# A change to a kernel

A Trainium2 kernel in raw Bass. Each change is traced through the code before it is run; then its result is given, and at the end why.

## The inputs

From the reference program:

~~~python
D_MODEL = 1024
BATCH = 1
SEQ = 512
DEPTH = 2
MLA_HEADS = 8
MLA_Q_LORA = 256
MLA_KV_LORA = 128
MLA_NOPE = 64
MLA_ROPE = 32
MLA_V = 64
DIFF_HEADS = 8
DIFF_HEAD_DIM = 32
DIFF_ROT = DIFF_HEAD_DIM // 4
DIFF_QK = DIFF_HEADS * 2 * DIFF_HEAD_DIM
DIFF_V = DIFF_HEADS * 2 * DIFF_HEAD_DIM
SSM_GROUP = 16
SSM_GROUPS = 32
SSM_WIDTH = SSM_GROUP * SSM_GROUPS
SSM_STATE = 64
N_BRANCH = 3
IN_WIDTH = MLA_Q_LORA + MLA_KV_LORA + MLA_ROPE + 2 * DIFF_QK + DIFF_V + SSM_WIDTH + N_BRANCH * D_MODEL
ROPE_THETA = 500000.0
Q_BLOCK = 128
N_EXPERTS = 32
N_GROUPS = 8
EXPERTS_PER_GROUP = N_EXPERTS // N_GROUPS
TOP_K = 2
EXPERT_FF = 512
MOE_BLOCK = 128
DN_ALPHA = (2 * DEPTH) ** 0.25
DN_BETA = (8 * DEPTH) ** -0.25
LN_EPS = 1e-5
RMS_EPS = 1e-6
kernel_name = "hybrid_mla_diff_s5_moe_deepnorm"
~~~

The reference program's inputs, by name, type and shape:

~~~text
x: float32 [1, 512, 1024]
positions: int32 [1, 512]
w_in: float32 [2, 1024, 5536]
b_gate: float32 [2, 3, 1024]
mla_q_norm: float32 [2, 256]
mla_w_uq: float32 [2, 256, 768]
mla_kv_norm: float32 [2, 128]
mla_w_ukv: float32 [2, 128, 1024]
mla_w_out: float32 [2, 512, 1024]
diff_lambda: float32 [2, 4, 32]
diff_subln: float32 [2, 64]
diff_w_out: float32 [2, 512, 1024]
ssm_a_re: float32 [2, 32, 64]
ssm_a_im: float32 [2, 32, 64]
ssm_log_dt: float32 [2, 32]
ssm_b_re: float32 [2, 32, 64, 16]
ssm_b_im: float32 [2, 32, 64, 16]
ssm_c_re: float32 [2, 32, 16, 64]
ssm_c_im: float32 [2, 32, 16, 64]
ssm_d: float32 [2, 512]
ssm_w_glu: float32 [2, 512, 2048]
w_o: float32 [2, 1024, 1024]
ln_gain: float32 [2, 2, 1024]
ln_bias: float32 [2, 2, 1024]
router_w: float32 [1024, 32]
router_bias: float32 [32]
moe_w_gate: float32 [2, 32, 1024, 512]
moe_w_up: float32 [2, 32, 1024, 512]
moe_w_down: float32 [2, 32, 512, 1024]
~~~

## The kernel

This version passes the check below. Parts that the changes do not touch are left out, as marked.

~~~python
import math
from contextlib import ExitStack
import numpy as np
import concourse.bass as bass
from concourse import mybir
F32 = mybir.dt.float32
I32 = mybir.dt.int32
U32 = mybir.dt.uint32
ALU = mybir.AluOpType
ACT = mybir.ActivationFunctionType
AXX = mybir.AxisListType.X
P = 128
BANK = 512
DEPTH = 2
SEQ = 512
# ... lines 16 to 26 left out
SSM_W, GROUP, GROUPS, STATES = 512, 16, 32, 64
OFF_GATE = OFF_SSM + SSM_W
STILES = GROUPS * STATES // P
FINE = 32
COARSE = SEQ // FINE
DOUBLINGS = 10
# ... lines 33 to 42 left out
FAR = 4096.0
ROUND = 12582912.0
TWO_PI = 2 * math.pi
# ... lines 46 to 53 left out
for _k, _w in CONST_W.items():
# ... lines 55 to 77 left out
    return c
def layer_table():
    li = np.array([0.8 - 0.6 * math.exp(-0.3 * l) for l in range(DEPTH)])
# ... lines 81 to 94 stand in the diff
    y_ready=(0, 1, 0, 0, 0, 0), g_used=(0, 4, 0, 0, 0, 0),
    gate_room=(2, 8, 0, 0, 0, 0),
    merged_ready=(0, 0, 0, 12, 0, 0),
    ln_var=(0, 0, 0, 0, 4, 4), ln_root=(0, 0, 0, 0, 4, 4), ln_ready=(0, 0, 0, 0, 4, 4),
)
for _b in range(7):
    RAISED[f"full{_b}"] = RAISED[f"b{_b}"]
    RAISED[f"free{_b}"] = RAISED[f"b{_b}"]
RAISED["free7"] = RAISED["b7"]
def at(name, phase, n, step=0):
    v = n
    for k, (ph, steps) in enumerate(STEPS.items()):
# ... lines 107 to 113 stand in the diff
    return b, {4: BASE4, 5: BASE5, 6: BASE6}[b][hh] + u
class Chain:
    def __init__(self, eng, sem):
        self.eng, self.sem, self.n = eng, sem, 0
    def reset(self):
        self.eng.sem_clear(self.sem)
        self.n = 0
    def add(self, ins):
        ins.then_inc(self.sem, 1)
        self.n += 1
        return ins
    def wait(self):
        if self.n:
            self.eng.wait_ge(self.sem, self.n)
    def then(self, ins):
        self.add(ins)
        self.wait()
def build(nc, t_in, consts, layer_consts, out):
    ctx = ExitStack()
    sb = ctx.enter_context(nc.sbuf_tensor("sb", [P, 53100], F32))
    psum = ctx.enter_context(nc.psum_tensor("psum", [P, 8, BANK], F32))
# ... lines 135 to 158 left out
    def const(name):
        return cst[:, CONST_AT[name]:CONST_AT[name] + CONST_W[name]]
    ident, ones = const("ident"), const("ones")
    xT = kept.take(KD, SEQ)
    uT = kept.take(4, SEQ)
# ... lines 164 to 186 left out
    a_re, a_im, dt_, inv_a = (a1.take(STILES) for _ in range(4))
    radius, phi = a1.take(STILES), a1.take(STILES)
    bbar = a1.take(2, STILES, GROUP)
    c_nat = a1.take(2, 4, STATES)
# ... lines 191 to 203 left out
    sm = a2.take(16, STILES)
# ... lines 205 to 208 left out
    q_h, k_h, v_h = a3.take(TT, 96), a3.take(TT, 96), a3.take(TT, 64)
# ... lines 210 to 212 left out
    p1, p2, pT = (a3.take(P * TT * (TT + 1) // 2) for _ in range(3))
# ... lines 214 to 223 left out
    pads = Area(x_at + 2048, x_at + 4096).take(4, 512)
    bT, cT = a3.take(2, 512), a3.take(2, 4, 32)
    rot = a3.take(2, 2, SEQ)
    rtm = a3.take(2, SEQ)
    bu = a3.take(2, 2, SEQ)
# ... lines 229 to 266 left out
    def sem(name):
        sems[name] = ctx.enter_context(nc.semaphore(name))
        return sems[name]
    setup_in = sem("setup_in")
    setup_ang = sem("setup_ang")
    setup_trig = sem("setup_trig")
    setup_zero = sem("setup_zero")
    layer_first = sem("layer_first").num
    full = [sem(f"full{b}") for b in range(8)]
    free = [sem(f"free{b}") for b in range(8)]
    L = {n: sem(n) for n in RAISED if n[0:4] not in ("full", "free") and not (n[0] == "b" and n[1:].isdigit())}
    small_in, wssm_in, wmla_in, wuq_in = sem("small_in"), sem("wssm_in"), sem("wmla_in"), sem("wuq_in")
    wd_in = [sem(f"wd_in{i}") for i in range(2)]
    x_saved, wo_in, x_back, ln_in, ln2_in, y_in_s = (sem(n) for n in ("x_saved", "wo_in", "x_back", "ln_in", "ln2_in", "y_in_s"))
# ... lines 281 to 288 stand in the diff
    pass_first = sem("pass_first").num
    STAGES = ("idx", "x0", "x1", "gate", "up", "h", "y0", "y1")
    efull = {b: sem(f"efull_{b}") for b in STAGES}
    efree = {b: sem(f"efree_{b}") for b in STAGES}
    ebank = {b: k for k, b in enumerate(STAGES)}
    sel_ready, he_ready, silu_ready, rows_ready = sem("sel_ready"), sem("he_ready"), sem("silu_ready"), sem("rows_ready")
    eg_in, eu_in, ed_in = ([sem(f"{n}_in{i}") for i in range(2)] for n in ("eg", "eu", "ed"))
    pass_last = sem("pass_last").num
    gathered = [sem(f"gathered{i}") for i in range(2)]
    scattered = [sem(f"scattered{i}") for i in range(2)]
    arr = {n: sem(f"arrive_{n}") for n in ("layer", "moe", "pass", "passed", "end")}
    go = {n: sem(f"go_{n}") for n in ("layer", "moe", "pass", "passed", "end")}
    tick = sem("tick")
    chains = {n: sem(f"chain_{n}") for n in ("pe", "act", "dve", "pool")}
    out_done = sem("out_done")
# ... lines 304 to 307 left out
    def host(sp, name, clears, start=True):
# ... lines 309 to 314 left out
    def claim(pe, b, phase, u, step=0):
        v = at(f"free{b}", phase, u, step)
        if not (isinstance(v, int) and v == 0):
            pe.wait_ge(free[b], v)
    def filled(eng, b, phase, u, step=0):
        eng.wait_ge(full[b], at(f"full{b}", phase, u + 1, step))
    def emptied(eng, b, phase, u, step=0):
        eng.wait_ge(free[b], at(f"free{b}", phase, u + 1, step))
# ... lines 323 to 327 left out
    S3 = lambda v, *shape: v.to_broadcast(list(shape))
# ... lines 329 to 331 left out
    def _(sp):
# ... lines 333 to 338 left out
        with sp.Fori(0, DEPTH) as l:
# ... lines 340 to 358 left out
            for dst, src in loads:
                sp.dma_start(dst, src).then_inc(small_in, 16)
# ... lines 361 to 368 left out
            def load_gate(b):
                sp.dma_start(gw, rows(wl[:, bass.ds(b * GATE_W + OFF_GATE, GATE_W)])).then_inc(gw_in, 16)
                sp.dma_start(gb[0:1, :], b_gate_flat[bass.ds(l, 1), bass.ds(b * GATE_W, GATE_W)]).then_inc(gw_in, 16)
            def serve_heads(c, par, last):
                sp.wait_ge(wd_in[par], 48 * (c // 2 + 1))
                sp.sem_inc(L["wd_ready"], 1)
                for hh in range(2):
                    for t in range(TT):
                        b, u = gate_at(hh, t)
                        emptied(sp, b, "heads", u, c)
                        sp.dma_start(gates_d[t * P:(t + 1) * P, bass.ds(c * 2 * GATE_W + hh * GATE_W, GATE_W)], gout[:, t % 2, :]).then_inc(gates_saved, 16)
                        if hh == 1 and t == 0 and not last:
                            load_diff(c + 2, par)
                        if t == TT - 1 and not (last and par == 1 and hh == 1):
                            load_gate(2 * c + hh + 1)
                        sp.wait_ge(gates_saved, c * 128 + 16 * (4 * hh + t + 1))
# ... lines 385 to 391 stand in the diff
                sp.sem_inc(L["gate_room"], 1)
            for c in range(4):
                serve_heads(c, c % 2, c >= 2)
            def load_branch(i, n):
                w2 = [rows(t_in["mla_w_out"][l]), rows(t_in["diff_w_out"][l]), rows(t_in["ssm_w_glu"][l])][i]
                if n:
                    filled(sp, 3, "merge", 2 * i + 1, 0)
# ... lines 399 to 401 left out
            sp.wait_ge(L["gelu_done"], at("gelu_done", "join", 1))
# ... lines 403 to 462 left out
    def _(pe):
        ch = Chain(pe, chains["pe"])
        pe.wait_ge(setup_in, 80)
        with pe.Fori(0, DEPTH) as l:
            meet(pe, "layer")
            def transpose_x(phase, u):
                for k in range(KD):
# ... lines 470 to 472 left out
                    mm.then_inc(full[k], 1)
            transpose_x("front", 0)
            pe.wait_ge(wssm_in, 16)
            for c in range(4):
# ... lines 477 to 481 left out
                mm.then_inc(full[c], 1)
            pe.wait_ge(wmla_in, 16)
            for t in range(TT):
                for k in range(KD):
                    mm = pe.matmul(psum[:, 4 + t, 0:MLA_COLS], xT[:, k, t * P:(t + 1) * P], w_mla[:, k, :], start=(k == 0), stop=(k == KD - 1))
                mm.then_inc(full[4 + t], 1)
            pe.wait_ge(L["lora_ready"], 1)
            for j in range(3):
                claim(pe, j, "front", 2)
                for t in range(TT):
                    mm = pe.transpose(psum[:, j, t * P:(t + 1) * P], lora[:, t, j * P:(j + 1) * P], ident)
                mm.then_inc(full[j], 1)
            for j in range(3):
                emptied(pe, j, "front", 2)
# ... lines 496 to 510 stand in the diff
                            mm = pe.matmul(psum[:, 4, t * 96:(t + 1) * 96], loraT[:, k, t * P:(t + 1) * P],
                                           uq[:, k, bass.ds(h * 96, 96)], start=(k == 0), stop=(k == 1))
                    mm.then_inc(full[4], 1)
                    claim(pe, 5, "heads", u5, c)
                    for t in range(TT):
                        mm = pe.matmul(psum[:, 5, t * P:(t + 1) * P], loraT[:, 2, t * P:(t + 1) * P],
                                       ukv[:, bass.ds(h * P, P)], start=True, stop=True)
                    mm.then_inc(full[5], 1)
                    if hh == 0:
                        pe.wait_ge(L["wd_ready"], at("wd_ready", "heads", 1, c))
                    for i, b in enumerate((6, 4)):
# ... lines 522 to 527 left out
                        mm.then_inc(full[b], 1)
                    pe.wait_ge(L["q_ready"], at("q_ready", "heads", hh + 1, c))
# ... lines 530 to 532 left out
                    mm.then_inc(full[5], 1)
                    pe.wait_ge(L["kv_ready"], at("kv_ready", "heads", hh + 1, c))
# ... lines 535 to 537 left out
                    mm.then_inc(full[6], 1)
                    def scores(q, k, u):
                        for t in range(TT):
                            claim(pe, t, "heads", us + u, c)
                            pe.matmul(psum[:, t, 0:(t + 1) * P], q[:, t * P:(t + 1) * P], k[:, 0:(t + 1) * P],
                                      start=True, stop=True).then_inc(full[t], 1)
                    def gate_tile(t):
# ... lines 545 to 551 left out
                        pe.matmul(dst, ones[0:1, :], gb[0:1, :], start=False, stop=True).then_inc(full[b], 1)
                    def attend(p, v, first4, first5, last6, ready):
                        for t in range(TT):
                            b, u = (4, first4 + t // 2) if t % 2 == 0 else (5, first5 + t // 2)
                            ready(t)
                            claim(pe, b, "heads", u, c)
                            for kb in range(t + 1):
                                mm = pe.transpose(psum[:, b, kb * P:(kb + 1) * P], causal_part(p, t, kb * P, (kb + 1) * P), ident)
                            mm.then_inc(full[b], 1)
                        claim(pe, 6, "heads", last6, c)
                        for t in range(TT):
                            b, u = (4, first4 + t // 2) if t % 2 == 0 else (5, first5 + t // 2)
                            emptied(pe, b, "heads", u, c)
                            for kb in range(t + 1):
                                mm = pe.matmul(psum[:, 6, t * 64:(t + 1) * 64], causal_part(pT, t, kb * P, (kb + 1) * P), v(kb),
                                               start=(kb == 0), stop=(kb == t))
                        mm.then_inc(full[6], 1)
# ... lines 569 to 574 stand in the diff
                        pe.sem_inc(tick, 1)
# ... lines 576 to 592 stand in the diff
                    gate_tile(1)
                    scores(dqT[32:64, :], dkT[32:64, :], 2)
                    def c_products(j):
                        tile = 2 * hh + j
                        pe.wait_ge(L["h_ready"], at("h_ready", "heads", tile + 1, c))
                        if tile == 0:
                            claim(pe, 7, "heads", 0, c)
# ... lines 600 to 606 left out
                    attend(p1, lambda kb: d_h[:, kb, 128:192], u4 + 6, u5 + 7, u6 + 8,
                           lambda t: pe.wait_ge(L["mix_ready"], at("mix_ready", "heads", 4 * hh + t + 1, c)))
                    c_products(1)
                pe.wait_ge(L["oa_ready"], at("oa_ready", "heads", 2, c))
# ... lines 611 to 613 left out
                mm.then_inc(full[4], 1)
            for i in range(4):
                claim(pe, i, "join", 0)
                for t in range(TT):
                    pe.wait_ge(L["ob_ready"], at("ob_ready", "join", t + 1))
                    mm = pe.transpose(psum[:, i, t * P:(t + 1) * P], ob_tok[:, t, 2 * i:2 * i + 2, :].rearrange("p a b -> p (a b)"), ident)
                mm.then_inc(full[i], 1)
# ... lines 621 to 623 left out
            pe.wait_ge(L["gelu_done"], at("gelu_done", "join", 1))
            with pe.Fori(0, 2) as n:
                for i in range(3):
# ... lines 627 to 629 left out
                    for t in range(TT):
                        tok = slice(t * P, (t + 1) * P)
                        b, u = t % 2, 2 * i + t // 2
                        src = (oaT, obT, yT)[i]
                        if i == 2:
# ... lines 635 to 637 left out
                            mm.then_inc(full[4 + b], 1)
# ... lines 639 to 641 left out
                        mm.then_inc(full[2 + b], 1)
            for k in range(KD):
# ... lines 644 to 647 left out
                mm.then_inc(full[k], 1)
# ... lines 649 to 651 left out
            for t in range(TT):
                for n in range(2):
# ... lines 654 to 656 left out
                    mm.then_inc(full[b], 1)
            for k in range(KD):
# ... lines 659 to 662 left out
                mm.then_inc(full[k], 1)
# ... lines 664 to 668 left out
            mm.then_inc(full[0], 1)
# ... lines 670 to 674 left out
            mm.then_inc(full[1], 1)
# ... lines 676 to 734 left out
    def _(act):
        ch = Chain(act, chains["act"])
        copy = lambda o, i: act.copy(o, i)
# ... lines 738 to 740 left out
        with act.Fori(0, DEPTH) as l:
            meet(act, "layer")
            ch.reset()
            for k in range(0, KD, 2):
                filled(act, k, "front", 0)
                copy(xT[:, k, :], psum[:, k, :]).then_inc(free[k], 1)
            act.wait_ge(small_in, 224)
            act.activation(dt_, dt_, ACT.Exp).then_inc(dt_ready, 1)
            act.wait_ge(lam_ready, 1)
            act.activation(lam[:, 0:2], lam[:, 2:4], ACT.Exp).then_inc(lam_exp, 1)
            for c in range(4):
                filled(act, c, "front", 1)
                copy(uT[:, c, :], psum[:, c, :]).then_inc(free[c], 1)
# ... lines 754 to 761 left out
            act.wait_ge(ang_ready, 1)
            for an, tab in ((ang, fine), (angc, coarse)):
                flat = tab.rearrange("p s a b -> p s (a b)")
                ch.add(act.activation(an[:, 1], an[:, 0], ACT.Abs))
                ch.wait()
                ch.add(act.activation(flat[:, 1], an[:, 0], ACT.Sin, scale=TWO_PI))
                ch.add(act.activation(flat[:, 0], an[:, 1], ACT.Sin, bias=half_pi, scale=-TWO_PI))
            act.drain().then_inc(trig_ready, 1)
            for j in range(3):
                filled(act, j, "front", 2)
                copy(loraT[:, j, :], psum[:, j, :]).then_inc(free[j], 1)
# ... lines 773 to 789 stand in the diff
                        act.wait_ge(krope_ready, 1)
                    ch.add(copy(k_h[:, :, 0:NOPE], kv[:, :, 0:NOPE]))
                    ch.add(copy(k_h[:, :, NOPE:96], krope))
                    copy(v_h, kv[:, :, NOPE:P]).then_inc(free[5], 1)
                    act.drain().then_inc(L["kv_ready"], 1)
                    for i, b in enumerate((6, 4)):
# ... lines 796 to 810 stand in the diff
                            act.activation(causal_part(p, t), psum[:, t, 0:(t + 1) * P], ACT.Exp, bias=soft[:, n, t:t + 1],
                                           scale=scale, accum_out=soft[:, 3 + n, t:t + 1]).then_inc(free[t], 1)
                    def take_p(b, u, t):
                        filled(act, b, "heads", u, c)
                        copy(causal_part(pT, t), psum[:, b, 0:(t + 1) * P]).then_inc(free[b], 1)
                    def take_gate(t):
                        b, u = gate_at(hh, t)
# ... lines 818 to 835 stand in the diff
                act.wait_ge(x_saved, 16)
                copy(oaT[:, bass.ds(c, 1), :].rearrange("p a n -> p (a n)"), psum[:, 4, :]).then_inc(free[4], 1)
            ch.reset()
            act.wait_ge(L["rms_mean"], at("rms_mean", "join", 1))
            act.activation(ms_b, ms_b, ACT.Sqrt).then_inc(L["rms_root"], 1)
            act.wait_ge(L["y_ready"], at("y_ready", "join", 0))
# ... lines 842 to 852 left out
            for k in range(0, KD, 2):
                filled(act, k, "tail", 0)
                copy(xT[:, k, :], psum[:, k, :]).then_inc(free[k], 1)
            roots(ln_st, "tail")
            for k in range(0, KD, 2):
                filled(act, k, "tail", 2)
                copy(xT[:, k, :], psum[:, k, :]).then_inc(free[k], 1)
# ... lines 860 to 863 left out
            with act.Fori(0, PASSES) as ps:
                with act.If(most_chosen > ps * SLOTS):
                    meet(act, "pass")
                    def take_x(q):
                        act.wait_ge(efull["x0"], q + 1)
                        copy(xgT[:, 0:4, :].rearrange("p a b -> p (a b)"), psum[:, ebank["x0"], :]).then_inc(efree["x0"], 1)
                    take_x(0)
                    with act.Fori(0, PAIRS // 2) as two:
                        for par in range(2):
# ... lines 873 to 878 left out
                            copy(hT.rearrange("p a b -> p (a b)"), psum[:, ebank["h"], :]).then_inc(efree["h"], 1)
                            act.wait_ge(efull["y0"], q + 1)
                            act.wait_ge(scattered[par], two * 16 + 16)
                            copy(yb[par][:, 0:BANK], psum[:, ebank["y0"], :]).then_inc(efree["y0"], 1)
# ... lines 883 to 887 left out
    def _(v):
        ch = Chain(v, chains["dve"])
        tt, ts, stt = v.tensor_tensor, v.tensor_scalar, v.scalar_tensor_tensor
# ... lines 891 to 895 left out
        ch.then(stt(out=rope_ang[:, 0], in0=rope_ang[:, 1], scalar=-PI_HI, in1=rope_ang[:, 0], op0=ALU.mult, op1=ALU.add))
        ch.then(stt(out=rope_ang[:, 0], in0=rope_ang[:, 1], scalar=-PI_LO, in1=rope_ang[:, 0], op0=ALU.mult, op1=ALU.add))
# ... lines 898 to 900 left out
        v.memset(half_pi, math.pi / 2).then_inc(setup_ang, 1)
# ... lines 902 to 908 left out
        with v.Fori(0, DEPTH) as l:
            meet(v, "layer")
            ch.reset()
            for k in range(1, KD, 2):
                filled(v, k, "front", 0)
                v.tensor_copy(xT[:, k, :], psum[:, k, :]).then_inc(free[k], 1)
            v.wait_ge(small_in, 224)
            ch.then(tt(rtmp[:, 0, 0:2, :], lam_in[:, 0:4:2, :], lam_in[:, 1:4:2, :], ALU.mult))
            v.tensor_reduce(lam[:, 2:4], rtmp[:, 0, 0:2, :], AXX, ALU.add).then_inc(lam_ready, 1)
# ... lines 918 to 928 stand in the diff
            v.sem_inc(L["rms_mean"], 1)
            v.wait_ge(L["rms_root"], 1)
            ch.then(v.reciprocal(ssum, rrt))
# ... lines 932 to 940 left out
            ch.add(tt(krope[:, :, 0:16], rtmp[:, 0, :, 0:16], rtmp[:, 1, :, 16:32], ALU.subtract))
            ch.then(tt(krope[:, :, 16:32], rtmp[:, 0, :, 16:32], rtmp[:, 1, :, 0:16], ALU.add))
            v.sem_inc(krope_ready, 1)
# ... lines 944 to 950 stand in the diff
                    ch.add(v.tensor_copy(q_h[:, :, 0:NOPE], q[:, :, 0:NOPE]))
                    ch.add(tt(t0, q[:, :, NOPE:96], cc_a.rearrange("p t a b -> p t (a b)"), ALU.mult))
                    ch.then(tt(t1, q[:, :, NOPE:96], ss_a.rearrange("p t a b -> p t (a b)"), ALU.mult))
                    v.sem_inc(free[4], 1)
                    ch.add(tt(q_h[:, :, 64:80], t0[:, :, 0:16], t1[:, :, 16:32], ALU.subtract))
                    ch.then(tt(q_h[:, :, 80:96], t0[:, :, 16:32], t1[:, :, 0:16], ALU.add))
                    v.sem_inc(L["q_ready"], 1)
                    v.wait_ge(L["diff_copied"], at("diff_copied", "heads", hh + 1, c))
# ... lines 959 to 967 left out
                    def maxima(n, scale):
                        for t in range(TT):
                            filled(v, t, "heads", us + n, c)
                            d = psum[:, t, t * P:(t + 1) * P]
                            ch.add(tt(d, d, const("causal"), ALU.add))
                        ch.wait()
                        for t in range(TT):
                            ch.add(v.tensor_reduce(soft[:, 6 + n, t:t + 1], psum[:, t, 0:(t + 1) * P], AXX, ALU.max))
                        ch.wait()
                        ch.then(ts(soft[:, n, :], soft[:, 6 + n, :], -scale, None, ALU.mult))
                        v.sem_inc(L["max_ready"], 1)
# ... lines 979 to 985 stand in the diff
                        ch.add(tt(xab[:, 0], xab[:, 0], xab[:, 1], ALU.add))
                        ch.add(tt(bi, bi, cos, ALU.mult))
                        ch.then(tt(br, br, sin, ALU.mult))
                        ch.then(tt(bi, bi, br, ALU.subtract))
                        if tile > 0:
                            v.wait_ge(L["g_used"], at("g_used", "heads", tile, c))
                        r = S3(radius[:, bass.ds(4 * c + tile, 1)], P, SEQ)
                        for i in range(2):
                            ch.add(v.tensor_tensor_scan(gsc[:, i, :], r, (xab[:, 0], bi)[i], 0.0, ALU.mult, ALU.add))
                        ch.wait()
                        v.sem_inc(L["scan_ready"], 1)
                    maxima(0, SCALE_A)
                    filled(v, 5, "heads", u5 + 2, c)
                    v.tensor_copy(dkT[0:64, :], psum[0:64, 5, :]).then_inc(free[5], 1)
# ... lines 1000 to 1006 stand in the diff
                    v.sem_inc(L["oa_ready"], 1)
                    maxima(1, SCALE_B)
                    maxima(2, SCALE_B)
                    scans(1)
                    emptied(v, 3, "heads", us + 2, c)
                    ch.then(v.reciprocal(soft[:, 9:11, :], soft[:, 4:6, :]))
# ... lines 1013 to 1038 left out
            v.wait_ge(L["rms_root"], at("rms_root", "join", 1))
            ch.then(v.reciprocal(ms_b, ms_b))
            for t in range(TT):
                ch.then(tt(ob_tok[:, t], ob_tok[:, t], S3(ms_b[:, t, :].unsqueeze(2), P, HEADS, 64), ALU.mult))
                ch.then(tt(ob_tok[:, t], ob_tok[:, t], S3(subln.unsqueeze(1), P, HEADS, 64), ALU.mult))
# ... lines 1044 to 1049 stand in the diff
                for i in range(3):
                    for t in range(TT):
                        b, u = t % 2, 2 * i + t // 2
                        m = merged[:, t, bass.ds(n * BANK, BANK)]
                        gate = gates[:, t, bass.ds(n * BANK + i * D_MODEL, BANK)]
# ... lines 1055 to 1071 left out
            def layernorm(st, g, b, t, phase):
# ... lines 1073 to 1075 left out
                ch.wait()
# ... lines 1077 to 1107 left out
            a, b, c_, d = (E4(bs)[:, :, :, j] for j in range(4))
# ... lines 1109 to 1126 left out
            ch.wait()
# ... lines 1128 to 1157 left out
            with v.Fori(0, PASSES) as ps:
                with v.If(most_chosen > ps * SLOTS):
                    meet(v, "pass")
                    def select(q, par):
                        tt(sel[par], S3(slots_now.unsqueeze(1).unsqueeze(1), P, TT, 2, SLOTS),
                           S3(slot_of[:, :, bass.ds(2 * q, 2)].unsqueeze(3), P, TT, 2, SLOTS), ALU.is_equal).then_inc(sel_ready, 1)
                    def take_rows(q, par, column, rows_to):
                        for i in range(2):
                            half, at_ = slice(i * SLOTS, (i + 1) * SLOTS), 8 * par + 2 * i + column
                            ins = ts(rows_to[par][half, :], psum[half, ebank["idx"], at_:at_ + 1], FAR, None, ALU.add)
                            if i == 0:
                                ins.then_inc(tick, 1)
# ... lines 1170 to 1200 left out
            for t in range(TT):
# ... lines 1202 to 1204 left out
                ch.wait()
# ... lines 1206 to 1210 left out
    def _(g):
        ch = Chain(g, chains["pool"])
        tt, ts = g.tensor_tensor, g.tensor_scalar
        g.wait_ge(setup_in, 80)
        ch.then(ts(row_none[:], const("tok")[:, 0:1], FAR, None, ALU.add))
# ... lines 1216 to 1262 stand in the diff
                ch.then(ts(x1, x0, ROUND, None, ALU.add))
# ... lines 1264 to 1270 stand in the diff
            ch.then(tt(d, wr, a_im, ALU.mult))
            ch.add(tt(a, a, b, ALU.add))
            ch.then(tt(c_, c_, d, ALU.subtract))
            ch.add(tt(wr, a, inv_a, ALU.mult))
            ch.then(tt(wi, c_, inv_a, ALU.mult))
            qr, qi = (S3(w.unsqueeze(2), P, STILES, GROUP) for w in (wr, wi))
            ch.add(tt(btmp[:, 0], b_in[:, 0], qr, ALU.mult))
            ch.then(tt(btmp[:, 1], b_in[:, 1], qi, ALU.mult))
            ch.then(tt(bbar[:, 0], btmp[:, 0], btmp[:, 1], ALU.subtract))
            ch.add(tt(btmp[:, 0], b_in[:, 1], qr, ALU.mult))
            ch.then(tt(btmp[:, 1], b_in[:, 0], qi, ALU.mult))
            ch.then(tt(bbar[:, 1], btmp[:, 0], btmp[:, 1], ALU.add))
            ch.then(ts(c_nat[:, 1], c_nat[:, 1], -1.0, None, ALU.mult))
            g.wait_ge(trig_ready, 1)
# ... lines 1285 to 1290 stand in the diff
                    def tab(which, i, width):
                        return which[:, i, bass.ds(4 * c + tile, 1), :].rearrange("p a n -> p (a n)")
                    cf, sf = (S3(tab(fine, i, FINE).unsqueeze(1), P, COARSE, FINE) for i in range(2))
                    cc, sc_ = (S3(tab(coarse, i, COARSE).unsqueeze(2), P, COARSE, FINE) for i in range(2))
# ... lines 1295 to 1301 left out
                    g.sem_inc(L["rot_ready"], 1)
                def back(tile):
# ... lines 1304 to 1309 left out
                    ch.then(tt(hst[:, tile % 2, 0], rtm[:, 0], rtm[:, 1], ALU.subtract))
                    ch.add(tt(rtm[:, 0], gr, sin, ALU.mult))
                    ch.then(tt(rtm[:, 1], gi, cos, ALU.mult))
# ... lines 1313 to 1336 stand in the diff
                with g.If(most_chosen > ps * SLOTS):
                    dma_sems = range(gathered[0].num, scattered[1].num + 1)
                    g.dma_reset(dma_sems)
# ... lines 1340 to 1391 left out
~~~

## The check

Each version is built for the chip and then run in the instruction-level simulator with its race detector on. The run must end, and the outputs must be finite and agree with the reference within bounds. A version can fail by a data race, a semaphore race, a deadlock, NaN or inf, wrong values, a read of memory that it has not written, or a refusal by the build. The simulator fills memory that was never written with NaN and refuses most reads of bytes that still belong to an earlier tile.

## Change 1, to the kernel above

~~~diff
--- before.py
+++ after.py
@@ -81,14 +81,14 @@
     return np.broadcast_to(np.stack([li, 1.0 - li], 1)[:, None, :], (DEPTH, P, 2)).astype(np.float32).copy()
 STEPS = dict(front=1, heads=4, join=1, merge=2, tail=1, last=1)
 RAISED = dict(
-    b0=(3, 6, 1, 0, 4, 0), b1=(3, 6, 1, 0, 4, 0), b2=(3, 6, 1, 6, 3, 0), b3=(2, 6, 1, 6, 3, 0),
-    b4=(2, 17, 0, 2, 3, 0), b5=(2, 18, 0, 2, 3, 0), b6=(2, 22, 0, 0, 3, 0), full7=(2, 0, 0, 0, 3, 0),
+    b0=(3, 7, 1, 0, 4, 0), b1=(3, 7, 1, 0, 4, 0), b2=(3, 7, 1, 6, 3, 0), b3=(2, 7, 1, 6, 3, 0),
+    b4=(2, 17, 0, 2, 3, 0), b5=(2, 18, 0, 2, 3, 0), b6=(2, 18, 0, 0, 3, 0), full7=(2, 0, 0, 0, 3, 0),
     b7=(2, 1, 0, 0, 3, 0),
     sq_sums=(1, 0, 0, 0, 0, 0), rms_mean=(1, 0, 1, 0, 0, 0), rms_root=(1, 0, 1, 0, 0, 0),
     lora_ready=(1, 0, 0, 0, 0, 0),
     q_ready=(0, 2, 0, 0, 0, 0), kv_ready=(0, 2, 0, 0, 0, 0), diff_copied=(0, 2, 0, 0, 0, 0),
     diff_ready=(0, 2, 0, 0, 0, 0), max_ready=(0, 6, 0, 0, 0, 0), mix_ready=(0, 8, 0, 0, 0, 0),
-    oa_ready=(0, 2, 0, 0, 0, 0), pads_ready=(0, 1, 0, 0, 0, 0), rot_ready=(0, 4, 0, 0, 0, 0),
+    oa_ready=(0, 2, 0, 0, 0, 0), pads_ready=(1, 1, 0, 0, 0, 0), rot_ready=(0, 4, 0, 0, 0, 0),
     scan_ready=(0, 4, 0, 0, 0, 0), h_ready=(0, 4, 0, 0, 0, 0),
     h_used=(0, 4, 0, 0, 0, 0), wd_ready=(0, 1, 0, 0, 0, 0),
     ob_ready=(0, 0, 4, 0, 0, 0), gelu_done=(0, 0, 1, 0, 0, 0),
@@ -107,7 +107,7 @@
         if ph == phase:
             return v + step * RAISED[name][k]
         v += steps * RAISED[name][k]
-BASE4, BASE5, BASE6 = (0, 8), (0, 9), (4, 13)
+BASE4, BASE5, BASE6 = (0, 8), (0, 9), (0, 9)
 GATE_AT = ((5, 3), (4, 5), (5, 6), (6, 7))
 def gate_at(hh, t):
     b, u = GATE_AT[t]
@@ -281,8 +281,8 @@
     gw_in, gates_saved = sem("gw_in"), sem("gates_saved")
     gates_in = [sem(f"gates_in{i}") for i in range(3)]
     wy_in = [sem(f"wy_in{i}") for i in range(4)]
-    dt_ready, lam_ready, lam_exp, ang_ready, trig_ready, inv_ready, coef_ready = (
-        sem(n) for n in ("dt_ready", "lam_ready", "lam_exp", "ang_ready", "trig_ready", "inv_ready", "coef_ready"))
+    dt_ready, lam_ready, lam_exp, ang_ready, trig_ready, disc_ready, coef_ready = (
+        sem(n) for n in ("dt_ready", "lam_ready", "lam_exp", "ang_ready", "trig_ready", "disc_ready", "coef_ready"))
     krope_ready, subln_ready = sem("krope_ready"), sem("subln_ready")
     score_ready, pick_ready, slots_ready, xmid_ready = (sem(n) for n in ("score_ready", "pick_ready", "slots_ready", "xmid_ready"))
     layer_last = sem("layer_last").num
@@ -385,7 +385,7 @@
                         sp.sem_inc(L["gate_room"], 1)
             for c in range(2):
                 load_diff(c, c)
-            sp.wait_ge(L["pads_ready"], at("pads_ready", "heads", 1))
+            sp.wait_ge(L["pads_ready"], at("pads_ready", "heads", 0))
             sp.wait_ge(krope_ready, 1)
             load_gate(0)
             for _i in range(2):
@@ -496,15 +496,15 @@
             pe.wait_ge(wuq_in, 32)
             with pe.Fori(0, 4) as c:
                 par_w = c % 2
-                pe.wait_ge(L["pads_ready"], at("pads_ready", "heads", 1, c))
+                pe.wait_ge(L["pads_ready"], at("pads_ready", "heads", 0, c))
                 for i in range(4):
-                    claim(pe, 6, "heads", i, c)
+                    claim(pe, i, "heads", 0, c)
                     for j in range(4):
-                        mm = pe.transpose(psum[:, 6, j * P:(j + 1) * P], pads[:, i, j * P:(j + 1) * P], ident)
-                    mm.then_inc(full[6], 1)
+                        mm = pe.transpose(psum[:, i, j * P:(j + 1) * P], pads[:, i, j * P:(j + 1) * P], ident)
+                    mm.then_inc(full[i], 1)
                 for hh in range(2):
                     h = 2 * c + hh
-                    u4, u5, u6, us = BASE4[hh], BASE5[hh], BASE6[hh], 3 * hh
+                    u4, u5, u6, us = BASE4[hh], BASE5[hh], BASE6[hh], 1 + 3 * hh
                     claim(pe, 4, "heads", u4, c)
                     for t in range(TT):
                         for k in range(2):
@@ -569,6 +569,12 @@
                     emptied(pe, 5, "heads", u5 + 1, c)
                     emptied(pe, 6, "heads", u6 + 1, c)
                     scores(qT[0:96, :], kT[0:96, :], 0)
+                    def b_product(j, i):
+                        claim(pe, 6, "heads", u6 + (2, 3, 4, 6)[2 * j + i], c)
+                        tile = 2 * hh + j
+                        pe.matmul(psum[:, 6, :], bT[:, i, tile * P:(tile + 1) * P], uT[:, bass.ds(c, 1), :].rearrange("p a n -> p (a n)"),
+                                  start=True, stop=True).then_inc(full[6], 1)
+                    b_product(0, 0)
                     pe.wait_ge(L["diff_ready"], at("diff_ready", "heads", hh + 1, c))
                     for i, b, u in ((0, 4, u4 + 2), (1, 5, u5 + 2)):
                         claim(pe, b, "heads", u, c)
@@ -576,17 +582,13 @@
                         for t in range(TT):
                             mm = pe.transpose(psum[0:64, b, t * P:(t + 1) * P], d_h[:, t, i * 64:(i + 1) * 64], ident)
                         mm.then_inc(full[b], 1)
-                    for j in range(2):
-                        for i in range(2):
-                            claim(pe, 6, "heads", u6 + 2 + 2 * j + i, c)
-                            if hh == 0 and j == 0 and i == 0:
-                                emptied(pe, 6, "heads", 3, c)
-                            tile = 2 * hh + j
-                            pe.matmul(psum[:, 6, :], bT[:, i, tile * P:(tile + 1) * P], uT[:, bass.ds(c, 1), :].rearrange("p a n -> p (a n)"),
-                                      start=True, stop=True).then_inc(full[6], 1)
+                        if i == 0:
+                            b_product(0, 1)
                     gate_tile(0)
-                    attend(p1, lambda kb: v_h[:, kb, :], u4 + 3, u5 + 4, u6 + 6,
+                    b_product(1, 0)
+                    attend(p1, lambda kb: v_h[:, kb, :], u4 + 3, u5 + 4, u6 + 5,
                            lambda t: emptied(pe, t, "heads", us, c))
+                    b_product(1, 1)
                     emptied(pe, 4, "heads", u4 + 2, c)
                     emptied(pe, 5, "heads", u5 + 2, c)
                     scores(dqT[0:32, :], dkT[0:32, :], 1)
@@ -773,17 +775,17 @@
             with act.Fori(0, 4) as c:
                 ch.reset()
                 for i in range(2):
-                    filled(act, 6, "heads", i, c)
-                    copy(bT[:, i, :], psum[:, 6, :]).then_inc(free[6], 1)
+                    filled(act, i, "heads", 0, c)
+                    copy(bT[:, i, :], psum[:, i, :]).then_inc(free[i], 1)
                 for i in range(2):
-                    filled(act, 6, "heads", 2 + i, c)
+                    filled(act, 2 + i, "heads", 0, c)
                     for j in range(4):
-                        ins = copy(cT[:, i, j, :], psum[:, 6, j * 160:j * 160 + 32])
+                        ins = copy(cT[:, i, j, :], psum[:, 2 + i, j * 160:j * 160 + 32])
                         if j < 3:
                             ch.add(ins)
-                    ins.then_inc(free[6], 1)
+                    ins.then_inc(free[2 + i], 1)
                 for hh in range(2):
-                    u4, u5, u6, us = BASE4[hh], BASE5[hh], BASE6[hh], 3 * hh
+                    u4, u5, u6, us = BASE4[hh], BASE5[hh], BASE6[hh], 1 + 3 * hh
                     filled(act, 5, "heads", u5, c)
                     kv = psum[:, 5, :].rearrange("p (t n) -> p t n", t=TT)
                     if hh == 0:
@@ -796,15 +798,14 @@
                         filled(act, b, "heads", (u6, u4 + 1)[i], c)
                         copy(d_h[:, 2 * i:2 * i + 2, :], psum[:, b, 0:384].rearrange("p (t n) -> p t n", t=2)).then_inc(free[b], 1)
                     act.drain().then_inc(L["diff_copied"], 1)
+                    def take_bu(j, i):
+                        filled(act, 6, "heads", u6 + (2, 3, 4, 6)[2 * j + i], c)
+                        copy(bu[:, j, i, :], psum[:, 6, :]).then_inc(free[6], 1)
                     filled(act, 5, "heads", u5 + 1, c)
                     copy(qT[0:96, :], psum[0:96, 5, :]).then_inc(free[5], 1)
+                    take_bu(0, 0)
                     filled(act, 4, "heads", u4 + 2, c)
                     copy(dqT[0:64, :], psum[0:64, 4, :]).then_inc(free[4], 1)
-                    def take_bu(j):
-                        tile = 2 * hh + j
-                        for i in range(2):
-                            filled(act, 6, "heads", u6 + 2 + 2 * j + i, c)
-                            copy(bu[:, tile % 2, i, :], psum[:, 6, :]).then_inc(free[6], 1)
                     def exps(n, p, scale):
                         act.wait_ge(L["max_ready"], at("max_ready", "heads", us + n + 1, c))
                         for t in range(TT):
@@ -818,18 +819,19 @@
                         filled(act, b, "heads", u, c)
                         act.wait_ge(L["gate_room"], at("gate_room", "heads", 4 * hh + t - 1, c))
                         act.activation(gout[:, t % 2, :], psum[:, b, 0:GATE_W], ACT.Sigmoid).then_inc(free[b], 1)
-                    take_bu(0)
+                    take_bu(0, 1)
                     exps(0, p1, SCALE_A)
-                    take_bu(1)
                     take_gate(0)
+                    take_bu(1, 0)
                     for t in range(TT):
                         take_p(4 + t % 2, (u4 + 3, u5 + 4)[t % 2] + t // 2, t)
+                    take_bu(1, 1)
                     exps(1, p1, SCALE_B)
                     take_gate(1)
                     exps(2, p2, SCALE_B)
                     take_gate(2)
                     take_gate(3)
-                    filled(act, 6, "heads", u6 + 6, c)
+                    filled(act, 6, "heads", u6 + 5, c)
                     for t in (1, 3):
                         take_p(5, u5 + 7 + t // 2, t)
                 filled(act, 4, "heads", 16, c)
@@ -918,11 +920,50 @@
             ch.add(tt(sm[:, 14], a_re, a_re, ALU.mult))
             ch.then(tt(sm[:, 15], a_im, a_im, ALU.mult))
             ch.then(tt(sm[:, 14], sm[:, 14], sm[:, 15], ALU.add))
-            v.reciprocal(inv_a, sm[:, 14]).then_inc(inv_ready, 1)
+            ch.add(v.reciprocal(inv_a, sm[:, 14]))
             ts(subln, subln, lyr[:, 1:2], None, ALU.mult).then_inc(subln_ready, 1)
             v.wait_ge(lam_exp, 1)
             ch.then(tt(lam[:, 2:3], lam[:, 0:1], lam[:, 1:2], ALU.subtract))
             ch.then(tt(lam[:, 0:1], lam[:, 2:3], lyr[:, 0:1], ALU.add))
+            zr, zi, pr, pi, a, b, c_, d, rho, wr, wi = (sm[:, i] for i in range(11))
+            v.wait_ge(dt_ready, 1)
+            ch.add(tt(zr, a_re, dt_, ALU.mult))
+            ch.then(tt(zi, a_im, dt_, ALU.mult))
+            ch.add(ts(zr, zr, 2.0 ** -DOUBLINGS, None, ALU.mult))
+            ch.then(ts(zi, zi, 2.0 ** -DOUBLINGS, None, ALU.mult))
+            ch.add(ts(pr, zr, 1 / 6, 1.0, ALU.mult, ALU.add))
+            ch.add(ts(rho, zr, 1 / 6, 1.0, ALU.mult, ALU.add))
+            ch.then(ts(pi, zi, 1 / 6, None, ALU.mult))
+            for k in (5, 4, 3, 2, 1):
+                ch.add(tt(a, zr, pr, ALU.mult))
+                ch.add(tt(b, zi, pi, ALU.mult))
+                ch.add(tt(c_, zr, pi, ALU.mult))
+                ch.add(tt(d, zi, pr, ALU.mult))
+                ch.then(tt(rho, zr, rho, ALU.mult))
+                o_r, o_i = (pr, pi) if k > 1 else (wr, wi)
+                ch.add(tt(a, a, b, ALU.subtract))
+                ch.then(tt(c_, c_, d, ALU.add))
+                if k > 1:
+                    ch.add(ts(rho, rho, 1 / k, 1.0, ALU.mult, ALU.add))
+                    ch.add(ts(o_r, a, 1 / k, 1.0, ALU.mult, ALU.add))
+                    ch.then(ts(o_i, c_, 1 / k, None, ALU.mult))
+                else:
+                    ch.add(ts(o_r, a, 1.0, None, ALU.mult))
+                    ch.then(ts(o_i, c_, 1.0, None, ALU.mult))
+            for _k in range(DOUBLINGS):
+                ch.add(tt(a, wr, wr, ALU.mult))
+                ch.add(tt(b, wi, wi, ALU.mult))
+                ch.add(tt(c_, wr, wi, ALU.mult))
+                ch.add(ts(d, wr, 2.0, None, ALU.mult))
+                ch.add(tt(zr, rho, rho, ALU.mult))
+                ch.then(ts(zi, rho, 2.0, None, ALU.mult))
+                ch.add(tt(a, a, b, ALU.subtract))
+                ch.add(tt(c_, c_, wi, ALU.add))
+                ch.then(tt(rho, zr, zi, ALU.add))
+                ch.add(tt(wr, a, d, ALU.add))
+                ch.then(ts(wi, c_, 2.0, None, ALU.mult))
+            ch.then(ts(radius, rho, 1.0, None, ALU.add))
+            v.sem_inc(disc_ready, 1)
             v.wait_ge(L["sq_sums"], 1)
             ch.add(ts(rrt[:, :, 0:1], ssum[:, :, 0:1], 1 / Q_LORA, RMS_EPS, ALU.mult, ALU.add))
             ch.then(ts(rrt[:, :, 1:2], ssum[:, :, 1:2], 1 / KV_LORA, RMS_EPS, ALU.mult, ALU.add))
@@ -944,7 +985,7 @@
             with v.Fori(0, 4) as c:
                 ch.reset()
                 for hh in range(2):
-                    u4, u5, u6, us = BASE4[hh], BASE5[hh], BASE6[hh], 3 * hh
+                    u4, u5, u6, us = BASE4[hh], BASE5[hh], BASE6[hh], 1 + 3 * hh
                     filled(v, 4, "heads", u4, c)
                     q = psum[:, 4, 0:384].rearrange("p (t n) -> p t n", t=TT)
                     t0, t1 = (tmp_h[:, i].rearrange("p (t n) -> p t n", t=TT) for i in range(2))
@@ -979,7 +1020,7 @@
                     def scans(j):
                         tile = 2 * hh + j
                         v.wait_ge(L["rot_ready"], at("rot_ready", "heads", tile + 1, c))
-                        emptied(v, 6, "heads", u6 + 3 + 2 * j, c)
+                        emptied(v, 6, "heads", u6 + (3, 6)[j], c)
                         cos, sin, br, bi = rot[:, tile % 2, 0], rot[:, tile % 2, 1], bu[:, tile % 2, 0], bu[:, tile % 2, 1]
                         ch.add(tt(xab[:, 0], br, cos, ALU.mult))
                         ch.then(tt(xab[:, 1], bi, sin, ALU.mult))
@@ -1000,7 +1041,7 @@
                     scans(0)
                     emptied(v, 3, "heads", us, c)
                     ch.then(v.reciprocal(soft[:, 9, :], soft[:, 3, :]))
-                    filled(v, 6, "heads", u6 + 6, c)
+                    filled(v, 6, "heads", u6 + 5, c)
                     ch.then(tt(oa_tok[:, :, hh * 64:hh * 64 + 64], psum[:, 6, 0:256].rearrange("p (t n) -> p t n", t=TT),
                                S3(soft[:, 9, :].unsqueeze(2), P, TT, 64), ALU.mult))
                     v.sem_inc(free[6], 1)
@@ -1044,6 +1085,8 @@
                 v.sem_inc(L["ob_ready"], 1)
             for i in range(4):
                 filled(v, i, "join", 0)
+                if i == 0:
+                    v.wait_ge(L["pads_ready"], at("pads_ready", "join", 0))
                 v.tensor_copy(obT[:, i, :], psum[:, i, :]).then_inc(free[i], 1)
             with v.Fori(0, 2) as n:
                 ch.reset()
@@ -1216,47 +1259,10 @@
         with g.Fori(0, DEPTH) as l:
             meet(g, "layer")
             ch.reset()
-            S = lambda i: sm[:, i]
-            zr, zi, pr, pi, a, b, c_, d, rho, wr, wi = (S(i) for i in range(11))
             g.wait_ge(small_in, 224)
             g.wait_ge(dt_ready, 1)
-            ch.add(tt(zr, a_re, dt_, ALU.mult))
-            ch.then(tt(zi, a_im, dt_, ALU.mult))
-            ch.add(ts(phi, zi, 1 / TWO_PI, None, ALU.mult))
-            ch.add(ts(zr, zr, 2.0 ** -DOUBLINGS, None, ALU.mult))
-            ch.then(ts(zi, zi, 2.0 ** -DOUBLINGS, None, ALU.mult))
-            ch.add(ts(pr, zr, 1 / 6, 1.0, ALU.mult, ALU.add))
-            ch.add(ts(rho, zr, 1 / 6, 1.0, ALU.mult, ALU.add))
-            ch.then(ts(pi, zi, 1 / 6, None, ALU.mult))
-            for k in (5, 4, 3, 2, 1):
-                ch.add(tt(a, zr, pr, ALU.mult))
-                ch.add(tt(b, zi, pi, ALU.mult))
-                ch.add(tt(c_, zr, pi, ALU.mult))
-                ch.add(tt(d, zi, pr, ALU.mult))
-                ch.then(tt(rho, zr, rho, ALU.mult))
-                o_r, o_i = (pr, pi) if k > 1 else (wr, wi)
-                ch.add(tt(a, a, b, ALU.subtract))
-                ch.then(tt(c_, c_, d, ALU.add))
-                if k > 1:
-                    ch.add(ts(rho, rho, 1 / k, 1.0, ALU.mult, ALU.add))
-                    ch.add(ts(o_r, a, 1 / k, 1.0, ALU.mult, ALU.add))
-                    ch.then(ts(o_i, c_, 1 / k, None, ALU.mult))
-                else:
-                    ch.add(ts(o_r, a, 1.0, None, ALU.mult))
-                    ch.then(ts(o_i, c_, 1.0, None, ALU.mult))
-            for _k in range(DOUBLINGS):
-                ch.add(tt(a, wr, wr, ALU.mult))
-                ch.add(tt(b, wi, wi, ALU.mult))
-                ch.add(tt(c_, wr, wi, ALU.mult))
-                ch.add(ts(d, wr, 2.0, None, ALU.mult))
-                ch.add(tt(zr, rho, rho, ALU.mult))
-                ch.then(ts(zi, rho, 2.0, None, ALU.mult))
-                ch.add(tt(a, a, b, ALU.subtract))
-                ch.add(tt(c_, c_, wi, ALU.add))
-                ch.then(tt(rho, zr, zi, ALU.add))
-                ch.add(tt(wr, a, d, ALU.add))
-                ch.then(ts(wi, c_, 2.0, None, ALU.mult))
-            ch.add(ts(radius, rho, 1.0, None, ALU.add))
+            ch.then(tt(sm[:, 11], a_im, dt_, ALU.mult))
+            ch.add(ts(phi, sm[:, 11], 1 / TWO_PI, None, ALU.mult))
             for an, steps, width in ((ang, const("fine"), FINE), (angc, const("coarse"), COARSE)):
                 x0, x1 = (an[:, i].rearrange("p (s n) -> p s n", n=width) for i in (0, 1))
                 ch.then(tt(x0, S3(phi.unsqueeze(2), P, STILES, width), S3(steps.unsqueeze(1), P, STILES, width), ALU.mult))
@@ -1264,7 +1270,8 @@
                 ch.then(ts(x1, x1, -ROUND, None, ALU.add))
                 ch.then(tt(x0, x0, x1, ALU.subtract))
             g.sem_inc(ang_ready, 1)
-            g.wait_ge(inv_ready, 1)
+            g.wait_ge(disc_ready, 1)
+            a, b, c_, d, wr, wi = (sm[:, i] for i in (4, 5, 6, 7, 9, 10))
             ch.add(tt(a, wr, a_re, ALU.mult))
             ch.add(tt(b, wi, a_im, ALU.mult))
             ch.add(tt(c_, wi, a_re, ALU.mult))
@@ -1285,6 +1292,17 @@
             for j in range(3):
                 g.wait_ge(free[j], at(f"free{j}", "front", 3))
             g.wait_ge(x_saved, 16)
+            def make_pads(c):
+                for i in range(2):
+                    src = bbar[:, i, bass.ds(4 * c, 4), :]
+                    ch.add(tt(pads[:, i].rearrange("p (j g q) -> p j g q", j=4, q=GROUP), S3(src.unsqueeze(2), P, 4, 8, GROUP),
+                              S3(const("bmask").rearrange("p (j g) -> p j g", j=4).unsqueeze(3), P, 4, 8, GROUP), ALU.mult))
+                    cn = c_nat[:, i, bass.ds(c, 1), :]
+                    ch.add(tt(pads[:, 2 + i].rearrange("p (g n) -> p g n", g=8), S3(cn, P, 8, STATES),
+                              S3(const("gmask").unsqueeze(2), P, 8, STATES), ALU.mult))
+                ch.wait()
+                g.sem_inc(L["pads_ready"], 1)
+            make_pads(0)
             with g.Fori(0, 4) as c:
                 ch.reset()
                 def turns(tile):
@@ -1313,24 +1331,16 @@
                     g.sem_inc(L["g_used"], 1)
                     ch.then(tt(hst[:, tile % 2, 1], rtm[:, 0], rtm[:, 1], ALU.add))
                     g.sem_inc(L["h_ready"], 1)
-                for i in range(2):
-                    src = bbar[:, i, bass.ds(4 * c, 4), :]
-                    ch.add(tt(pads[:, i].rearrange("p (j g q) -> p j g q", j=4, q=GROUP), S3(src.unsqueeze(2), P, 4, 8, GROUP),
-                              S3(const("bmask").rearrange("p (j g) -> p j g", j=4).unsqueeze(3), P, 4, 8, GROUP), ALU.mult))
-                    cn = c_nat[:, i, bass.ds(c, 1), :]
-                    ch.add(tt(pads[:, 2 + i].rearrange("p (g n) -> p g n", g=8), S3(cn, P, 8, STATES),
-                              S3(const("gmask").unsqueeze(2), P, 8, STATES), ALU.mult))
-                ch.wait()
-                g.sem_inc(L["pads_ready"], 1)
                 turns(0)
                 turns(1)
                 back(0)
+                filled(g, 3, "heads", 0, c)
+                make_pads((c + 1) % 4)
                 turns(2)
                 back(1)
                 turns(3)
                 back(2)
                 back(3)
-                filled(g, 6, "heads", 3, c)
             meet(g, "moe")
             most_chosen = g.value_load(most[0:1, 0:1], min_val=0, max_val=SEQ)
             with g.Fori(0, PASSES) as ps:
~~~

### Trace

Step 1. The hunks in order.
- RAISED: `b0`..`b3` heads 6→7, `b6` heads 22→18, `pads_ready` gains one raise in front. `max_ready=(0, 6, ...)` is unchanged.
- BASE6 becomes (0, 9).
- Semaphore `inv_ready` becomes `disc_ready`.
- SP waits for `pads_ready` at index 0 of heads instead of 1.
- PE: pads transposes move from bank 6 to banks 0 to 3, use 0; `us` becomes `1 + 3 * hh`.
- PE: the four `bT` matmuls become `b_product`, spread over the head, bank 6 uses 2, 3, 4, 6; the attention output moves to u6 + 5.
- ACT: pads copies read banks 0 to 3; `us` changes alike; `take_bu(j, i)` takes one copy at a time.
- DVE: discretisation of `sm` and `radius` comes over from Pool; `us` changes; scans and output take new bank 6 indices; a `pads_ready` wait is added in join.
- Pool: keeps `phi` through `sm[:, 11]`, waits `disc_ready`; `make_pads` runs once ahead, then after `filled(g, 3, "heads", 0, c)`.

Step 2. Bank 6 count. Per head on PE: use 0 (the `(6, 4)` loop), use 1 (kT), then `(2, 3, 4, 6)` for b_products, 5 for attend, 7 for the gate by `GATE_AT`, 8 for the last attend. That is 9 per head, 18 per trip, which agrees with `b6` 18 and BASE6 (0, 9). PE issues 2, 3, gate 0 on bank 5, 4, then attend's 5, then 6, so claims rise. ACT's order of takes, (0,0), (0,1), (1,0), (1,1), agrees. The ordering of indices is sound.

Step 3. Banks 0 to 3. One pads use and 2 × 3 score uses give 7 per trip, so `RAISED` is right. For hh = 0, `us = 1`, scores u = 0, 1, 2 take uses 1, 2, 3; for hh = 1, `us = 4`, uses 4, 5, 6. `filled(v, t, "heads", us + n, c)` and `emptied(v, 3, "heads", us, c)` index these banks and so follow correctly.

Step 4. `pads_ready`. At c = 0, `at("pads_ready", "heads", 0, 0)` is 1, met by `make_pads(0)` before the loop. At c = 2 it is 3, met by the raise in trip c = 1. Pool raises 1 + 4 = 5 per layer; DVE's join wait asks for 1 + 4 × 1 + 0 = 5. Is an overwrite of `pads` ordered after PE's reads? `filled(g, 3, "heads", 0, c)` waits for the increment on the last of the four transposes' groups; by the TensorE page matmuls complete in program order, so groups i = 0..3 have all read. At c = 3 the extra `make_pads((c + 1) % 4)` rewrites slice 0, which is unused. SP asks for value 1, which Pool reaches without SP's heads service. These close.

Step 5. The moved discretisation. DVE uses `sm` 0 to 10, 14, 15; Pool writes `sm[:, 11]` and later reads and writes 4 to 7, 9, 10 only after `g.wait_ge(disc_ready, 1)`. `v.sem_inc(disc_ready, 1)` follows `ch.then(ts(radius, ...))`, whose wait covers every chain entry, `inv_a`'s reciprocal among them, since it is now `ch.add`. `dt_` is read after `v.wait_ge(dt_ready, 1)`; ACT raises that after `small_in`, ahead of `lam_ready`, so no cycle arises there. `ang_ready` on Pool does not depend on DVE's block. Within DVE the groups `add ... then` keep reads after the waits: for example `rho` is rewritten by `ch.then` before its `ts`. All operands are SBUF. Nothing fails here.

Step 6. Which other expressions take `us`? It changed meaning: formerly a score number within the trip, now a bank use that counts the pads. One unchanged ACT line uses it for another semaphore:
`act.wait_ge(L["max_ready"], at("max_ready", "heads", us + n + 1, c))`.
`max_ready` does not count pads. At c = 0, hh = 0, n = 0, `at` starts with v = 1 + 0 + 1 = 2, adds 1 × 0 for front, and returns 2 + 0 × 6 = 2. Before the change it returned 1.

Step 7. Can `max_ready` reach 2 there? The only printed raise is the `v.sem_inc(L["max_ready"], 1)` at the end of `maxima`, once a call. DVE's order is `maxima(0, SCALE_A)` (value 1), the dkT copy, `scans(0)`, then `emptied(v, 3, "heads", us, c)`, and only later `maxima(1, SCALE_B)` (value 2).
The `emptied` wait asks for `free3` at front 2 + 1 + 1 = 4. Front gives 2, the pads copy gives the third, and the fourth is the increment on the `ACT.Exp` of `exps(0, ...)` for t = 3. ACT is held at the `max_ready` wait before that exp. So DVE waits for ACT's free of bank 3, and ACT waits for DVE's second maxima.

Step 8. Could `maxima(1)` be reached some other way? It also needs `scores(..., 1)`, whose `claim(pe, t, "heads", us + 1, c)` waits for the same frees, and PE reaches it only after `attend`, whose `ready` is `emptied(pe, t, "heads", us, c)`. PE too is held by the missing exps. No engine can break the cycle. There is no printed second raiser.

Step 9. Do the engines reach this point? ACT's `take_bu(0, 0)`, dqT and `take_bu(0, 1)` need matmuls that PE issues before `attend`; bank 6 uses 2 and 3 are freed by ACT itself. `scans(0)` needs `rot_ready` from `turns(0)` and `free6` at u6 + 4, both ahead of the cycle. Even a stall there would be another hang, not a pass.

Step 10. The rest, briefly. `scans(1)` waits for use 6, after DVE's own free of use 5, so it makes no cycle by itself. A last-trip count shows the same fault: at hh = 1, n = 2, ACT asks for 4 + 2 + 1 = 7 where the trip raises 6.

Step 11. Weighing. The bank indices, pads hand-over and discretisation hold on the printed lines. The shifted `us` in the `max_ready` wait demands one raise too many in the first trip of the first layer, and that raise lies behind a wait on the waiter. The cycle is independent of timing, so the forecast is that the run stops with ACT, DVE and PE waiting on each other before any output.

Verdict before the run: it deadlocks (chance of passing: 2 in 100).

### Result

The version failed with a data race.

~~~text
RaceCondition: Single-core race (core 0)
READ(sb) without proper synchronization with prior op WRITE(sb) which is Pool instruction #8, but this READ is only synchronized with Pool instructions through #7.
Prior Instruction I-4202 :  PL TensorScalarPtr wait:S[chain_pool]>=1 out=[dt.float32@sb_set+24719:[[53100, 128], [1, 16]]] in=[dt.float32@sb_set+39683:[[53100, 128], [1, 16]], 0.15915494309189535] op0=AluOpType.mult reverse0=False op1=AluOpType.bypass reverse1=False apply_transpose=False is_tensor_scalar_addr=False is_scalar_tensor_tensor=False is_tensor_tensor_scan=False negate_second_output=False  update:S[chain_pool]++1
Current Instruction I-4203 :  PL TensorTensor out=[dt.float32@sb_set+39763:[[53100, 128], [1, 512]]] in=[dt.float32@sb_set+24719:[[53100, 128], [1, 16], [0, 32]], dt.float32@sb_set+680:[[53100, 128], [0, 16], [1, 32]]] op=AluOpType.mult  update:S[chain_pool]++1
~~~

## Trying a fix

Pool instruction I-4203 reads `sb` at 24719, `phi`, while I-4202, Pool #8, may still be writing it. I-4202's own wait, `chain_pool>=1`, covers only the product in `sm[:, 11]`. The change leaves `ch.add(ts(phi, ...))` directly before the `x0` product; the deleted `ch.then` calls used to wait after it. `ch.add` only counts, and `ch.then` waits after its own instruction, so nothing waits for count 2 before I-4203. A repair must put that wait or an explicit drain between the two; `ch.then` on the `phi` line puts the wait there. Step 6's fault is real too: `us` now counts the pads use, so ACT's first `max_ready` wait asks for 2 where `maxima(0, SCALE_A)` has raised 1. Its index must be `us + n`; the bank indices keep `us`.

~~~diff
--- before.py
+++ after.py
@@ -808,5 +808,5 @@
                     copy(dqT[0:64, :], psum[0:64, 4, :]).then_inc(free[4], 1)
                     def exps(n, p, scale):
-                        act.wait_ge(L["max_ready"], at("max_ready", "heads", us + n + 1, c))
+                        act.wait_ge(L["max_ready"], at("max_ready", "heads", us + n, c))
                         for t in range(TT):
                             act.activation(causal_part(p, t), psum[:, t, 0:(t + 1) * P], ACT.Exp, bias=soft[:, n, t:t + 1],
@@ -1263,5 +1263,5 @@
             g.wait_ge(dt_ready, 1)
             ch.then(tt(sm[:, 11], a_im, dt_, ALU.mult))
-            ch.add(ts(phi, sm[:, 11], 1 / TWO_PI, None, ALU.mult))
+            ch.then(ts(phi, sm[:, 11], 1 / TWO_PI, None, ALU.mult))
             for an, steps, width in ((ang, const("fine"), FINE), (angc, const("coarse"), COARSE)):
                 x0, x1 = (an[:, i].rearrange("p (s n) -> p s n", n=width) for i in (0, 1))
~~~

Pool now waits for count 2 before it reads `phi`. The ACT wait asks for 1, 2, 3 in the first head and 4, 5, 6 in the second, matching six raises a trip. Neither edit adds a raise. The early race hid everything later: the reuse of `pads`, the spread bank 6 uses and left-out lines that take `us` or the shared area run here for the first time. Their printed counts close, so a pass is likely. Chance of passing: 82 in 100.

The patched version passed the check.

The run passes with both edits and confirms the wait on `phi`. It was not run on a chip. The `phi` edit cures the race and gives up no overlap that was safe, nor any part of the change. The `max_ready` edit rests on the count alone: no run reached the first `exps` with the old index, and none tested that hunk by itself. The printed code shows no other place to mend; lines are left out, and for those only the passing run speaks.

## Why change 1 failed

A Pool instruction that reads what an earlier Pool instruction wrote needs a semaphore wait that covers the write, or an explicit drain, between the two; the message shows this pair without one. Before the change, the `ch.then` calls of the discretisation stood there and waited on the whole chain count.

On a chip the case is unclear: both operands span 128 partitions, so each core reads what it wrote itself. The Trainium skill's GPSIMD page states the stale read for a different core.

The second fault's rule, by the code's own count: a wait must ask for no more raises than can come before it.

The trace in hindsight. Step 5 went wrong. It listed Pool's `sm[:, 11]` and closed with "Nothing fails here", testing DVE's `add ... then` groups but never the two lines left on Pool. The reader of `phi` was not looked for, though the printed code shows it on the next Pool instruction.

Steps 6 to 8 recount correctly. The patched version does not have this fault: with `us + n` it asks for 1 at the first `exps`. The deadlock itself was not run, since the race was reported first: Pool meets it before the heads loop. Step 11 repeated the error of step 5 by saying that the discretisation holds on the printed lines, and its forecast that the run stops with ACT, DVE and PE waiting on each other was not what the run showed.

To carry over. When a block of chained instructions is moved off an engine, take each `ch.add` left behind and find the `ch.then`, `ch.wait` or drain that now stands between it and its first reader on the same engine, Pool to Pool included.
